# A change to a kernel

A Trainium2 kernel in raw Bass. Each change is traced through the code before it is run; then its result is given, and at the end why.

## The inputs

From the reference program:

~~~python
D_MODEL = 1024
BATCH = 1
SEQ = 256
DEPTH = 2
GRID_W = 64
CTX_LEN = 256
N_MIXERS = 3
D_FF = 4 * D_MODEL
DEEPNORM_ALPHA = (2 * DEPTH) ** 0.25
DEEPNORM_BETA = (8 * DEPTH) ** -0.25
LN_EPS = 1e-5
RMS_EPS = 1e-6
GLA_HEADS = 4
GLA_DK = D_MODEL // 2
GLA_DV = D_MODEL
GLA_HK = GLA_DK // GLA_HEADS
GLA_HV = GLA_DV // GLA_HEADS
GLA_RANK = 16
GLA_GATE_NORM = 16.0
GLA_CHUNK = 64
GLA_IN = 2 * GLA_DK + 2 * GLA_DV + 2 * GLA_RANK
SSD_DI = 2 * D_MODEL
SSD_HEADDIM = 64
SSD_HEADS = SSD_DI // SSD_HEADDIM
SSD_GROUPS = 8
SSD_REP = SSD_HEADS // SSD_GROUPS
SSD_STATE = 128
SSD_CONV = 5
SSD_CHUNK = 64
SSD_GN = SSD_GROUPS * SSD_STATE
SSD_CONV_DIM = SSD_DI + 2 * SSD_GN
SSD_IN = SSD_DI + SSD_CONV_DIM + 2 * SSD_HEADS
HY_ORDER = 2
HY_SHORT = 3
HY_EMB = 33
HY_FW = 64
HY_DECAY_TARGET = 1e-2
HY_FAST_DECAY = 0.3
HY_SLOW_DECAY = 1.5
HY_FILTER_GAIN = 0.05
HEAD_DIM = 64
ROPE_BASE = 10000.0
EPS = 1e-6
NEG_INF = -1e30
Q_BLOCK = 128
NA_HEADS = 8
NA_WIN_R = 8
NA_WIN_C = 16
def setup_inputs(seed=0):
    out = dict(first_inputs(seed))
    for name, value in second_inputs(seed + 1).items():
        if name != "x":
            out[name + "_2"] = value
    return out
def setup_inputs(seed=0):
    import zlib
    import numpy as np
    out = dict(_drawn_inputs(seed))
    spreads = {}
    factors = {'gla_b_a2': 5.122,
     'gla_norm': 8.0,
     'ssd_conv_b': 8.0,
     'ssd_d': 8.0,
     'ssd_norm': 8.0,
     'na_rpb_2': 8.0,
     'na_q_g_2': 8.0,
     'na_k_g_2': 8.0,
     'mla_cq_g_2': 8.0,
     'mla_ckv_g_2': 6.794,
     'mla_q_g_2': 8.0,
     'mla_k_g_2': 8.0,
     'diff_q_g_2': 8.0,
     'diff_k_g_2': 8.0,
     'diff_lk1_2': 5.045,
     'diff_lq2_2': 8.0,
     'diff_lk2_2': 3.063,
     'diff_subln_g_2': 3.768}
    for name, (base, spread) in spreads.items():
        noise = np.random.default_rng([zlib.crc32(name.encode()), seed]).standard_normal(out[name].shape)
        drawn = base * np.exp(spread * noise) if base else spread * noise
        out[name] = __import__('jax').numpy.asarray(drawn.astype(out[name].dtype))
    for name, factor in factors.items():
        out[name] = (out[name] * factor).astype(out[name].dtype)
    return out
~~~

## The kernel

This version passes the check below. Parts that the changes do not touch are left out, as marked.

~~~python
import math
from contextlib import ExitStack, contextmanager, nullcontext
import concourse.bass as bass
from concourse import mybir
from concourse.alu_op_type import AluOpType as ALU
F32 = mybir.dt.float32
F32R = mybir.dt.float32r
U8 = mybir.dt.uint8
ACT = mybir.ActivationFunctionType
AX_X = mybir.AxisListType.X
P = 128
D = 1024
KD = D // P
NCTX = 256
NLAT = 256
T = NCTX + NLAT
TT = T // P
CTX, LAT, ALL = (0, NCTX), (NCTX, T), (0, T)
ROW = 64
NCH = T // ROW
DEPTH = 2
# ... lines 22 to 25 left out
GH, GDK, GDV = 4, 128, 256
# ... lines 27 to 35 left out
NAH, MLH, DFH = 8, 8, 4
MQK, MNOPE, MROPE = 96, 64, 32
QL, KVL = 384, 256
BANKS = (0, 1, 2, 3)
RAW = 4
RING = 4
SLOT = 1024
VK = SLOT // 512
VS = KD // VK
FIRST = 3
# ... lines 46 to 51 stand in the diff
SHARED = {"halves_ready": "unit_scaled", "rank_rounded": "hat_edges", "norm_summed": "tables_made", "roped": "hat_factors", "mixed_gated": "maps_combined", "mixed_squared": "rows_final", "power_added": "rows_ready", "vectors_added": "unit_made", "group_summed": "unit_scaled", "group_turned": "top_made", "group_flat": "top_ready",
          "group_copied": "prob_ready", "group_biased": "prob_scaled", "group_shifted": "prob_turned",
          "second_made": "layer_normed", "tile_weighed": "rows_turned", "weighed_added": "rows_final", "weights_squared": "maps_combined", "power_ready": "slabs_in_0_3", "power_rates": "slabs_in_0_4", "power_spread": "values_mixed", "pairs_ready": "slabs_in_0_0", "second_copied": "scaled", "slabs_in_1_0": "values_mixed",
# ... lines 55 to 58 left out
QUAD = 32
# ... lines 60 to 63 left out
class Build:
# ... lines 65 to 86 left out
        self.joint = None
    def sem(self, name):
        name = SHARED.get(name, name)
        if name not in self.sems:
            self.sems[name] = self.ctx.enter_context(self.nc.semaphore(name))
            self.total[name] = self.base[name] = 0
        return self.sems[name]
    def tick(self, name, by=1):
        sem = self.sem(name)
        self.total[SHARED.get(name, name)] += by * self.times
        return sem
    def nth(self, name, n):
        self.sem(name)
        return self.base[SHARED.get(name, name)] + n
# ... lines 101 to 110 left out
        self.joint = None
    def plan(self, phase, sources, ends, engine, low=None, banks=BANKS, narrow=()):
        first, t0 = len(self.slots), len(self.tiles)
        for n, (src, kt, w) in enumerate(sources):
            part = low if isinstance(low, str) or low is None else low[n]
# ... lines 116 to 131 left out
                self.release.append(("product_done", len(self.tiles)))
# ... lines 133 to 146 left out
        _, kt, w, _ = self.slots[n]
        return self.wslots[:, n % RAW, 0:kt * w].rearrange("p (k w) -> p k w", k=kt)
    def part(self, buffer, n):
        _, kt, w, _ = self.slots[n]
# ... lines 151 to 156 left out
    def low(self, n):
        return self.paired(self.whi_r, n)[:, :, 1, :] if self.slots[n][2] == QUAD else self.part(self.wlo_r, n)
    def stream(self, sp, phase, ahead=False):
        first, count, _, _ = self.phases[phase]
# ... lines 161 to 175 left out
    def weights_split(self, n):
        return self.sem(f"weights_split_{self.slots[n][3]}"), self.split_nth[n]
# ... lines 178 to 188 left out
    def split_weights(self, engine, name, upto):
        upto = min(upto, len(self.slots) - 1)
        for n in range(self.next_split[name], upto + 1):
            if self.slots[n][3] == name:
                engine.wait_ge(self.sem("weights_rounded"), self.round_nth[n])
                engine.tensor_tensor(self.low(n), self.slot(n), self.high(self.whi, n), ALU.subtract)\
                    .then_inc(self.tick(f"weights_split_{name}"), 1)
        self.next_split[name] = max(self.next_split[name], upto + 1)
    def last_slot(self, g):
        return self.tiles[g][0]
    def passes(self, n, cols, parts):
        hi, lo = self.part(self.whi_r, n), self.part(self.wlo_r, n)
        out = []
        for k in range(self.slots[n][1]):
            xh, xl = parts(k)
            out += [(hi[:, k, cols], xh), (hi[:, k, cols], xl), (lo[:, k, cols], xh)]
        return out
# ... lines 206 to 212 left out
    def input(self, cols):
        return lambda k: (self.UH_r[:, k, cols[0]:cols[1]], self.UL_r[:, k, cols[0]:cols[1]])
    def evacuated(self, g):
        _, engine, nth = self.tiles[g]
        return self.sem(f"evacuated_{engine}"), nth + 1
    def reads_out(self, g):
        return self.tick(f"evacuated_{self.tiles[g][1]}")
    def bank(self, g):
        return self.psum[:, self.banks[g][0], :]
# ... lines 222 to 224 left out
    def product(self, pe, g, out_of, pairs, first=True, last=True, frees=True):
        if first:
            self.wait_bank(pe, g)
        for i, (l, r) in enumerate(pairs):
            ins = pe.matmul(out_of(self.bank(g)), l, r, start=first and i == 0, stop=last and i == len(pairs) - 1,
                            skip_group_check=not (first and last))
        if last:
            ins.then_inc(self.tick("product_done"), 1)
        elif frees:
            ins.then_inc(self.tick("weights_used"), 1)
    def first_products(self, pe, n, g, cols, beside=None):
# ... lines 236 to 241 left out
            pe.wait_ge(self.sem("input_split"), self.nth("input_split", k + 1))
# ... lines 243 to 253 left out
                pe.wait_ge(self.sem("input_split"), self.nth("input_split", k + 1))
# ... lines 255 to 265 left out
    def products(self, pe, phase, j, cols, parts):
        s0, _, t0, _ = self.phases[phase]
        pe.wait_ge(*self.weights_split(s0 + j))
        self.product(pe, t0 + j, lambda x: x[:, cols[0]:cols[1]], self.passes(s0 + j, slice(0, P), parts))
# ... lines 270 to 279 left out
        s0, _, t0, _ = self.phases[phase]
        n, g0 = s0 + s, t0 + s // VS * TT
# ... lines 282 to 286 left out
    def first_products_by_token(self, pe, phase, beside):
        s0, _, t0, _ = self.phases[phase]
# ... lines 289 to 294 left out
            pe.wait_ge(self.sem("input_split"), self.nth("input_split", 1))
# ... lines 296 to 301 left out
        for s in range(VS):
# ... lines 303 to 307 left out
            for i in range(VK):
# ... lines 309 to 311 left out
                pe.wait_ge(self.sem("input_split"), self.nth("input_split", k + 1))
                for j in range(TT):
                    xh, xl = self.tokens(k, j)
                    self.product(pe, t0 + j, lambda x: x, [(xh, hi[:, i, :]), (xl, hi[:, i, :]), (xh, lo[:, i, :])],
                                 first=k == 0, last=k == KD - 1, frees=i == VK - 1 and j == TT - 1)
# ... lines 317 to 330 left out
        b.psum = ctx.enter_context(nc.psum_tensor("psum", [P, 8, 512], F32))
        b.wslots = b.sb(ctx, "wslots", [P, RAW, SLOT])
        b.eps = b.sb(ctx, "eps", [P, 2])
# ... lines 334 to 338 left out
        b.H2 = b.sb(ctx, "h2", [P, KD, T])
        b.ident = b.sb(ctx, "ident", [P, P])
        b.snake = b.sb(ctx, "snake", [P, P])
        b.ones = b.sb(ctx, "ones", [P, P])
        b.half_ones = b.sb(ctx, "half_ones", [P, P])
        b.cols = b.sb(ctx, "cols", [P, 5, P])
        b.mod1 = b.sb(ctx, "mod1", [P, DEPTH, 48, 2])
        b.mod2 = b.sb(ctx, "mod2", [P, DEPTH, 24, 2])
        b.small = b.sb(ctx, "small", [P, 2 * AM])
# ... lines 348 to 373 left out
C_ADAB, C_DTB, C_ALOG = (2, 0), (2, 96), (2, 97)
# ... lines 375 to 379 left out
def make_plan(b):
# ... lines 381 to 389 left out
    def feature_major(phase, w, engine="act", low="pool", banks=BANKS, narrow=()):
        s = tiles(w, KD)
        b.plan(phase, s, [1] * len(s), engine, low, banks, narrow)
    def token_major(phase, w, low="pool"):
# ... lines 394 to 424 left out
    z0, g0 = 3744, 5280
    def mix(l, r):
        a, u = g0 + r * D, d["w_br_2"][l, r]
        gate = tiles(d["w_in_2"][l][:, a:a + D], KD)
        pairs = [x for i in range(KD // 2) for x in (gate[2 * i], gate[2 * i + 1],
                                                     (u[:, 2 * i * P:2 * (i + 1) * P], BW // P, 2 * P))]
        b.plan(f"mix{l}_{r}", pairs, [1, 1, 2] * (KD // 2), ["act", "act", "dve"] * (KD // 2), "dve",
               MIX_BANKS if r < 2 else BANKS, range(len(pairs)) if l == DEPTH - 1 else ())
# ... lines 433 to 439 stand in the diff
        s = [x for a, e in ((1536, 1920), (1920, 2176), (2208 - QUAD, 2208), (z0 + BW, z0 + 2 * BW)) for x in tiles(w[:, a:e], KD)]
        b.plan(f"latent{l}", s, [1] * len(s), ["dve"] * RANKS + ["act"] * (len(s) - RANKS), "pool", LATENT_BANKS,
               (0, 1, 2, *range(RANKS + 1, len(s))) if own else ())
# ... lines 443 to 453 left out
def ada_step(b, pe, phase, i, bank, own=False):
    s0, _, t0, _ = b.phases[phase]
    r, k = divmod(i, KD)
    blk = 1 if phase == "ada_scan" else 0
    if k == 0 and r and not own:
        pe.wait_ge(*b.evacuated(t0 + r - 1))
# ... lines 460 to 463 left out
        ins = pe.matmul(b.psum[32 * q:32 * q + 32, bank, :], b.ada_c[:, blk, k, :],
                        b.slot(n)[:, 0, q % 2 * 512:(q % 2 + 1) * 512], start=k == 0, stop=k == KD - 1,
                        skip_group_check=True)
        if q % 2 and not (k == KD - 1 and q == 3):
            ins.then_inc(b.tick("weights_used"), 1)
    if k == KD - 1:
        ins.then_inc(b.tick("product_done"), 1)
def ada_copy(b, act, phase, r, bank):
    g = b.phases[phase][2] + r
    act.wait_ge(b.sem("product_done"), g + 1)
    act.wait_ge(b.sem("vectors_turned"), ADA_ROUND[phase] + r)
    act.activation(b.ada_flat[:], b.psum[:, bank, :], ACT.Copy).then_inc(b.reads_out(g), 1)
def ada_turn(b, pe, phase, r, bank):
    pe.wait_ge(*b.evacuated(b.phases[phase][2] + r))
    for t in range(4):
        ins = pe.transpose(b.psum[:, bank, t * P:(t + 1) * P], b.ada_flat[:, t * P:(t + 1) * P], b.ident[:])
# ... lines 480 to 482 left out
def ada_finish(b, engine, r, src):
# ... lines 484 to 487 left out
    bias = b.cols[:, where[0], where[1] + m0:where[1] + m0 + AM].rearrange("p (q t) -> p q t", q=4)
# ... lines 489 to 501 left out
        elif not blk and vec in (2, 5):
            engine.tensor_scalar(v, v, 1.0 / ALPHA, None, ALU.mult).then_inc(b.tick("vectors_shifted"), 1)
class VectorSums:
# ... lines 505 to 507 left out
        self.SUM, self.TURNED = banks
# ... lines 509 to 524 left out
    def add(self, dve, m):
# ... lines 526 to 528 left out
        A = len(self.accs)
# ... lines 530 to 532 left out
        for v in range(2):
            acc, c = self.accs[g % A][:, 2 * v:2 * v + 2, :], b.ada_c[:, self.vectors[g][0], k, v:v + 1]
# ... lines 535 to 565 left out
        src = self.b.psum[:, self.TURNED, :].rearrange("p (t v h w) -> p h t v w", t=4, v=2, h=2)
# ... lines 567 to 586 left out
        bias = b.cols[:, where[0], at:at + KD].rearrange("p (h t) -> p h t", h=2).unsqueeze(3).broadcast_to([P, 2, KD // 2, 2])
# ... lines 588 to 596 left out
        elif not blk and vec in (2, 5):
            engine.tensor_scalar(v, v, 1.0 / ALPHA, None, ALU.mult)
def idle_work(b, pe, bank, n, w=4):
    for _ in range(n):
        pe.matmul(b.psum[:, bank, 0:w * P], b.ident[:], b.ones[:].unsqueeze(1).broadcast_to([P, w, P]), start=True, stop=True)
# ... lines 602 to 693 left out
            act.wait_ge(b.sem("product_done"), g + 1)
# ... lines 695 to 701 left out
        src = b.psum[:, self.TURNED[z], 0:2 * P].rearrange("p (t a c w) -> p a c t w", t=2, a=2, c=2)
        bias = b.cols[:, C_ADAB[0], C_ADAB[1]:C_ADAB[1] + 2 * KD]
# ... lines 704 to 785 left out
        scale = b.cols[:, C_ADAB[0], C_ADAB[1] + KD:C_ADAB[1] + 2 * KD]
# ... lines 787 to 797 left out
        engine.wait_ge(b.sem("input_split"), b.nth("input_split", k - 1))
# ... lines 799 to 804 left out
        ins = dve.tensor_scalar(b.raw[:, k % 2, a:e], b.H1[:, k, a:e], b.mod1[:, l, sc + k, v:v + 1],
                                b.mod1[:, l, sh + k, v:v + 1], ALU.mult, ALU.add)
# ... lines 807 to 815 left out
def residual(b, dve, l, gate, seg, g, m, rate=None, ahead=AHEAD):
    b.split_weights(dve, "dve", b.last_slot(g) + ahead)
    dve.wait_ge(b.sem("product_done"), g + 1)
    src = b.bank(g)
    if rate is not None:
        src, (a, e) = rate[1], seg
# ... lines 822 to 828 left out
        ins = dve.scalar_tensor_tensor(b.H1[:, m, a:e], src[:, a:e], b.mod1[:, l, gate * KD + m, v:v + 1],
                                       b.H1[:, m, a:e], ALU.mult, ALU.add)
    ins.then_inc(b.reads_out(g), 1)
class LayerSums:
    SHIFT, SUM, SQUARES = 4, 5, 6
    RING = 4
    def __init__(self, b, st, l, gate, seg, g0, late, rate=None, sq=None, acc=None):
        self.b, self.l, self.gate, self.seg, self.g0, self.late = b, l, gate, seg, g0, late
        self.n = seg[1] - seg[0]
        self.shift = b.sb(st, "ln_shift", [P, self.n])
        self.sq = b.sb(st, "ln_sq", [P, self.RING, self.n]) if sq is None else sq
        self.acc = b.sb(st, "ln_acc", [P, 2, self.n]) if acc is None else acc[:, :, 0:self.n]
        self.rate = None if rate is None else (rate[:], b.sb(st, "ln_scaled", [P, T]))
    def tile(self, m):
        return self.b.H1[:, m, self.seg[0]:self.seg[1]]
# ... lines 844 to 889 left out
        def add_square(m):
            if m >= 2:
                dve.wait_ge(b.sem("squares_summed"), b.nth("squares_summed", m - 1))
            dve.wait_ge(b.sem("tile_squared"), b.nth("tile_squared", m + 1))
            dve.tensor_tensor(self.acc[:, 1, :], self.sq[:, 0, :] if m == 1 else self.acc[:, 1, :], self.sq[:, m % self.RING, :],
                              ALU.add).then_inc(b.tick("squares_summed"), 1)
# ... lines 896 to 922 left out
        super().__init__(b, st, l, gate, seg, g0, late, sq=sq, acc=acc)
        self.w0 = (2 * l + 1) * KD
# ... lines 925 to 985 left out
        def add_square(m):
            if m >= 2:
                dve.wait_ge(b.sem("squares_summed"), b.nth("squares_summed", m - 1))
            dve.wait_ge(b.sem("tile_squared"), b.nth("tile_squared", m + 1))
            dve.tensor_tensor(self.acc[:, 1, :], self.sq[:, 0, :] if m == 1 else self.acc[:, 1, :], self.sq[:, m % self.RING, :],
                              ALU.add).then_inc(b.tick("squares_summed"), 1)
# ... lines 992 to 1019 left out
    act.activation(x, x, ACT.Identity, bias=column(b, C_LNB, w), scale=column(b, C_LNG, w)).then_inc(b.tick("layer_normed"), 1)
def layer_norm_stage(b, l, i, seg, follow, room=None, bring=None):
    a, e = seg
    n = e - a
    nt = n // P
    MEAN, SUM, SQUARES, RATE = 4, 5, 6, 7
    parts = [(v, x) for v, x in enumerate((LAT, CTX)) if seg == ALL or v == 0]
    w0 = (2 * l + i) * KD
    st = ExitStack()
    with st:
        stat = b.sb(st, "ln_stat", [P, 3, TT])
# ... lines 1031 to 1034 left out
        def tile(k):
            return b.H1[:, k, a:e]
        with b.stage() as block:
            @block.sync
            def _(sp):
                if bring:
                    bring(sp)
                b.load(sp, follow[2] + RING + RAW - 1)
            @block.tensor
            def _(pe):
                def spread(bank, row):
                    for t in range(nt):
                        ins = pe.transpose(b.psum[:, bank, t * P:(t + 1) * P], stat[:, row, t:t + 1].broadcast_to([P, P]), b.ident[:])
                    return ins
                pe.wait_ge(b.sem("mean_ready"), b.nth("mean_ready", 1))
                spread(MEAN, 0).then_inc(b.tick("mean_spread"), 1)
                pe.wait_ge(b.sem("rates_ready"), b.nth("rates_ready", 1))
# ... lines 1052 to 1061 left out
                    act.wait_ge(b.sem("scaled"), b.nth("scaled", k + 1))
# ... lines 1063 to 1074 left out
                    dve.tensor_tensor(tile(k), tile(k), b.psum[:, RATE, 0:n], ALU.mult).then_inc(b.tick("scaled"), 1)
# ... lines 1076 to 1084 left out
                dve.wait_ge(b.sem("deviation_ready"), b.nth("deviation_ready", 1))
# ... lines 1086 to 1088 left out
                dve.wait_ge(b.sem("rate_spread"), b.nth("rate_spread", 1))
# ... lines 1090 to 1109 left out
def layer_input_norm(b):
    a, e = LAT
    nt = NLAT // P
    MEAN, SUM, SQUARES, RATE, POWER = 4, 5, 6, 7, 5
    n0, _, g0, _ = b.phases["na_qk0"]
    w0 = 3 * KD
# ... lines 1116 to 1118 left out
        stat = b.sb(st, "in_stat", [P, 9, 2])
# ... lines 1120 to 1124 left out
        def tile(k):
            return b.H1[:, k, a:e]
        with b.stage() as block:
            @block.sync
            def _(sp):
                b.load(sp, n0 + RING + RAW - 1)
            @block.tensor
            def _(pe):
                def spread(bank, src):
                    for t in range(nt):
                        ins = pe.transpose(b.psum[:, bank, a + t * P:a + (t + 1) * P], src[:, t:t + 1].broadcast_to([P, P]),
                                           b.ident[:])
                    return ins
# ... lines 1138 to 1140 left out
                pe.wait_ge(b.sem("rates_ready"), b.nth("rates_ready", 1))
# ... lines 1142 to 1153 left out
                    act.wait_ge(b.sem("scaled"), b.nth("scaled", k + 1))
# ... lines 1155 to 1180 left out
                    dve.tensor_tensor(tile(k), tile(k), b.psum[:, RATE, a:e], ALU.mult).then_inc(b.tick("scaled"), 1)
# ... lines 1182 to 1184 left out
                        dve.wait_ge(b.sem("input_split"), b.nth("input_split", k - 1))
# ... lines 1186 to 1205 left out
                dve.wait_ge(b.sem("deviation_ready"), b.nth("deviation_ready", 1))
                dve.reciprocal(var, var).then_inc(b.tick("rates_ready"), 1)
                dve.wait_ge(b.sem("rates_ready"), b.nth("rates_ready", 1))
# ... lines 1209 to 1214 left out
                dve.wait_ge(b.sem("deviation_ready"), b.nth("deviation_ready", 2))
                dve.reciprocal(power, power).then_inc(b.tick("power_rates"), 1)
                dve.wait_ge(b.sem("rate_spread"), b.nth("rate_spread", 1))
# ... lines 1218 to 1254 left out
        u0, _, t0, _ = b.phases[f"ffn{l}_up0"]
# ... lines 1256 to 1395 left out
            def _(pool):
                if second:
                    for g in range(len(vectors.vectors)):
                        vectors.finish(pool, g, True)
                else:
                    sums.pool_weights(pool)
# ... lines 1402 to 1520 left out
            def _(pool):
                front.pool(pool)
                pool.memset(wa[:], 0.0).then_inc(b.tick("padded"), 1)
                pool.memset(reset[:], 1.0).then_inc(b.tick("reset_ready"), 1)
                pool.wait_ge(b.sem("reset_ready"), b.nth("reset_ready", 1))
                pool.memset(reset[:].rearrange("p (c r) -> p c r", r=P)[:, :, 0:1], 0.0).then_inc(b.tick("reset_ready"), 1)
# ... lines 1527 to 1677 left out
def gla_core(b, qk, v, cum, oT, stat):
    d = b.dram
    qT, kT = qk[:, :, 0, :], qk[:, :, 1, :]
    INV = 1.0 / GATE_NORM
# ... lines 1682 to 1742 left out
            def _(sp):
                sp.wait_ge(b.sem("vectors_added"), b.nth("vectors_added", 0))
                sp.wait_ge(b.sem("gate_summed"), b.nth("gate_summed", 0))
                sp.dma_start(wide_masks, d["c_gla_masks"].rearrange("p (z n k) -> p z n k", z=2, k=P))\
                    .then_inc(b.tick("masks_in", 16), 16)
                sp.dma_start(diag2[:], d["c_diag2"]).then_inc(b.tick("masks_in", 16), 16)
                b.stream(sp, "ada_core")
# ... lines 1750 to 1959 left out
            def _(pool):
                def finish_vectors(r):
                    pool.wait_ge(b.sem("vectors_copied"), b.nth("vectors_copied", r + 1))
                    ada_finish(b, pool, 1 + r, vec)
                for r in range(2):
                    finish_vectors(r)
# ... lines 1966 to 2065 left out
            def _(sp):
                b.stream(sp, "gla_out")
# ... lines 2068 to 2168 left out
def ssd_project(b, xs, bt, bT, cT, z, s, tok, dskip, rows, pick, unit, hide):
    d = b.dram
    R = 2 * SH
# ... lines 2172 to 2189 left out
            def _(sp):
                sp.dma_start(dskip[:], d["ssd_d"][0:1, :].broadcast_to([P, SH]))\
                    .then_inc(b.tick("scan_constants_in", 16), 16)
                for phase in ("ssd_dt", "ssd_z", "ssd_xbc"):
                    b.stream(sp, phase)
# ... lines 2195 to 2217 left out
            def _(pool):
                b.split_weights(pool, "pool", x0 + xn - 1)
# ... lines 2220 to 2345 left out
    def spread(ap):
        return ap.unsqueeze(2).broadcast_to([P, SH, SHD])
# ... lines 2348 to 2365 left out
            def _(sp):
                b.stream(sp, "ada_scan")
# ... lines 2368 to 2587 left out
def ssd_out(b, y, yh, yl, power):
# ... lines 2589 to 2591 left out
    with st:
# ... lines 2593 to 2598 left out
        with b.stage() as block:
            w0, _, wt, wn = b.phases["ssd_out"]
            SUM = 4
            @block.sync
            def _(sp):
                b.stream(sp, "ssd_out")
            @block.tensor
            def _(pe):
                def passes(s):
                    k0 = s % 2 * KD
                    return b.passes(w0 + s, slice(0, P), lambda k: (yh_r[:, k0 + k, :], yl_r[:, k0 + k, :]))
                def first_product(f):
# ... lines 2611 to 2614 left out
                    b.product(pe, wt, lambda x: x[:, NCTX:T], passes(s)[3 * k:3 * k + 3], first=f == 0, last=f == NF - 1,
                              frees=k == KD - 1)
# ... lines 2617 to 2630 left out
            def _(act):
# ... lines 2632 to 2643 left out
                act.activation(rate[:], b.psum[:, SUM, 0:NLAT], ACT.Sqrt, bias=b.eps[:, 1:2], scale=1.0 / SDI)\
                    .then_inc(b.tick("deviation_ready"), 1)
# ... lines 2646 to 2652 left out
                last = b.last_slot(wt + wn - 1)
# ... lines 2654 to 2658 left out
            def _(dve):
# ... lines 2660 to 2675 left out
                dve.wait_ge(b.sem("deviation_ready"), b.nth("deviation_ready", 1))
                dve.reciprocal(rate[:], rate[:]).then_inc(b.tick("rates_ready"), 1)
                dve.wait_ge(b.sem("rates_ready"), b.nth("rates_ready", 1))
                sums.vector(dve)
def attention_layer(b, l, out):
    last = l == DEPTH - 1
    seg = LAT if last else ALL
    st = ExitStack()
    with st:
        o = b.sb(st, "att_o", [P, 3, BW // P, T])
        with ExitStack() as heads:
# ... lines 2687 to 2693 stand in the diff
            with ExitStack() as latent:
                at = b.nc.sbuf_base
# ... lines 2696 to 2706 left out
                with ExitStack() as fill:
                    attend_pairs(b, l, 1, n, last, MixFill(b, fill, l, 0, seg, o))
            project_heads(b, l, "diff", seg, {**m, "z": o[:, 2]})
# ... lines 2710 to 2722 stand in the diff
        stat = b.sb(st, "in_stat", [P, TT])
        raw = b.sb(st, "in_raw", [P, 2, NLAT])
        with b.stage() as block:
            @block.sync
            def _(sp):
# ... lines 2728 to 2758 stand in the diff
                    (c, d), v, k = units[u]
# ... lines 2760 to 2779 stand in the diff
    if n >= 2:
        pe.wait_ge(b.sem("deviation_ready"), b.nth("deviation_ready", n - 1))
    w = cols[1] - cols[0]
    pe.matmul(b.psum[0:rows, 4 + n % 2, 0:w], ones, sq[0:rows, n % 2, 0:w], start=True, stop=True)\
        .then_inc(b.tick("square_added"), 1)
def square_for_norm(b, pool, n, g, x, sq, rows, cols):
    pool.wait_ge(*b.evacuated(g))
# ... lines 2787 to 2789 left out
    pool.tensor_tensor(sq[0:rows, n % 2, 0:w], x, x, ALU.mult).then_inc(b.tick("squared"), 1)
def deviation_for_norm(b, act, n, rstd, rows, cols, width):
# ... lines 2792 to 2795 left out
    act.activation(rstd[0:rows, n % 2, 0:w], b.psum[0:rows, 4 + n % 2, 0:w], ACT.Sqrt,
                         bias=b.eps[0:rows, 1:2], scale=1.0 / width).then_inc(b.tick("deviation_ready"), 1)
def scale_for_norm(b, dve, n, x, rstd, rows, cols, gain):
    w = cols[1] - cols[0]
    r = rstd[0:rows, n % 2, 0:w]
    dve.wait_ge(b.sem("deviation_ready"), b.nth("deviation_ready", n + 1))
    dve.reciprocal(r, r).then_inc(b.tick("dve_step"), 1)
# ... lines 2803 to 2819 left out
def project_heads(b, l, kind, seg, m):
    d = b.dram
    rope = kind == "diff"
    gains = (C_NAQ, C_NAK) if kind == "na" else (C_DFQ, C_DFK)
    st = ExitStack()
    with st:
        sq = b.sb(st, "head_sq", [P, 2, T])
        rstd = b.sb(st, "head_rstd", [P, 2, T])
        if rope:
            tab = b.sb(st, "rope_tab", [P, 2, NLAT])
            turn = b.sb(st, "rope_turn", [P, P])
# ... lines 2831 to 2836 stand in the diff
            return (m["q"] if n < 4 else m["k"])[:, n % 4, NCTX:T]
        with b.stage() as block:
            q0, _, qt, _ = b.phases[f"{kind}_qk{l}"]
            v0, _, vt, _ = b.phases[f"{kind}_v{l}"]
            z0, _, zt, _ = b.phases[f"{kind}_z{l}"]
            @block.sync
            def _(sp):
                if rope:
                    sp.wait_ge(b.sem("scores_ready"), b.nth("scores_ready", 0))
                    sp.dma_start(tab[:], d["c_rope_diff"]).then_inc(b.tick("rope_in", 16), 16)
                    sp.dma_start(turn[:], d["c_turn_diff"]).then_inc(b.tick("rope_in", 16), 16)
                for x in ("qk", "v", "z"):
                    b.stream(sp, f"{kind}_{x}{l}")
            @block.gpsimd
            def _(pool):
                for n in range(8):
                    b.split_weights(pool, "pool", q0 + n + AHEAD)
                    square_for_norm(b, pool, n, qt + n, tile(n), sq, P, cols[n])
                b.split_weights(pool, "pool", z0 + 3 + AHEAD)
# ... lines 2856 to 2873 stand in the diff
                        if j == 0:
                            pe.wait_ge(b.sem("rope_in"), b.nth("rope_in", 32))
                            pe.wait_ge(b.sem("lam_products"), b.nth("lam_products", 1))
                            pe.wait_ge(b.sem("deviation_ready"), b.nth("deviation_ready", 8))
# ... lines 2878 to 2882 left out
            def _(act):
# ... lines 2884 to 2892 stand in the diff
                for n in range(5, 8):
                    deviation_for_norm(b, act, n, rstd, P, cols[n], 64)
                b.round_weights(act, v0 + VS - 1 + AHEAD)
                for j in range(TT):
                    act.wait_ge(b.sem("product_done"), vt + j + 1)
                    act.activation(m["v"][:, j, :], b.bank(vt + j), ACT.Copy).then_inc(b.reads_out(vt + j), 1)
                if rope:
                    act.wait_ge(*b.evacuated(sum(b.phases[f"mix{l}_0"][2:]) - 1))
                for j in range(4):
                    b.round_weights(act, b.last_slot(zt + j) + AHEAD)
                    act.wait_ge(b.sem("product_done"), zt + j + 1)
                    act.activation(m["z"][:, j, seg[0]:seg[1]], b.bank(zt + j)[:, seg[0]:seg[1]], ACT.Silu)\
                        .then_inc(b.reads_out(zt + j), 1)
# ... lines 2906 to 2909 left out
            def _(dve):
                if rope:
# ... lines 2912 to 2917 stand in the diff
                    dve.wait_ge(b.sem("rope_in"), b.nth("rope_in", 32))
# ... lines 2919 to 2931 left out
def project_latent(b, l, seg, m, c):
# ... lines 2933 to 2939 left out
    units = [("q", j) for j in (latent if seg == LAT else latent + context)]
# ... lines 2941 to 2946 left out
    with st:
        room = b.H1[:].rearrange("p k t -> p (k t)")
        x = room[:, 0:3 * MLH * MQK].rearrange("p (i h c) -> p i h c", i=3, h=MLH)
        sq = room[:, 3 * MLH * MQK:5 * MLH * MQK].rearrange("p (i n) -> p i n", i=2)
# ... lines 2951 to 2955 left out
        pairs = b.sb(st, "mla_pairs", [2 * QUAD, MROPE])
# ... lines 2957 to 2969 left out
        def halves(y):
# ... lines 2971 to 2978 left out
            def _(sp):
                sp.wait_ge(b.sem("square_added"), b.nth("square_added", 0))
                sp.dma_start(tab[:], d["c_rope_mla"]).then_inc(b.tick("rope_in", 16), 16)
                sp.dma_start(turn[:], d["c_turn_mla"]).then_inc(b.tick("rope_in", 16), 16)
                for y in ("uq", "ukv"):
                    b.stream(sp, f"mla_{y}{l}")
# ... lines 2985 to 3214 left out
def attend_pairs(b, l, r, m, last, fill):
# ... lines 3216 to 3218 left out
    PAIRS = 4
# ... lines 3220 to 3632 left out
def attend_maps(b, l, m, last, fill):
# ... lines 3634 to 3653 left out
    with st:
# ... lines 3655 to 3661 left out
        with b.stage() as block:
            @block.sync
            def _(sp):
                b.load(sp, fill.end + RAW - 1)
# ... lines 3666 to 3729 left out
            def _(act):
                def exps(n):
                    for a in range(2):
# ... lines 3733 to 3735 left out
                        act.activation(prob[:, n % 2, a, 0:keys(n)], b.psum[:, SCORE[a], 0:keys(n)], ACT.Exp,
                                       bias=top[:, n % 2, a, 1:2], scale=scale, accum_out=den[:, n % 2, a:a + 1])\
# ... lines 3738 to 3759 left out
            def _(pool):
                fill.pool(pool, 0, fill.steps)
            @block.vector
            def _(dve):
# ... lines 3764 to 3792 left out
                def subnorm(gq):
                    dve.wait_ge(b.sem("deviation_ready"), b.nth("deviation_ready", gq + 1))
                    x = ss[:, gq, :]
                    dve.reciprocal(x, x).then_inc(b.tick("dve_step"), 1)
# ... lines 3797 to 3825 left out
def merge(b, l, seg, o, out):
# ... lines 3827 to 3829 left out
    with st:
# ... lines 3831 to 3833 left out
        oh = b.sb(st, "merge_o_hi", [P, BW // P, T])
        ol = b.sb(st, "merge_o_lo", [P, BW // P, T])
# ... lines 3836 to 3842 stand in the diff
            final = b.sb(st, "final", [P, KD, NLAT])
            tok = b.sb(st, "out_tokens", [P, 2, D])
            PIECES = ((0, 4), (4, KD - 1), (KD - 1, KD))
        with b.stage() as block:
            first = b.phases[f"mix{l}_2"][0]
            w0, _, wt, _ = b.phases[f"merge{l}"]
# ... lines 3849 to 3860 left out
            def _(pe):
# ... lines 3862 to 3864 left out
                def turn(j):
                    pe.wait_ge(*b.evacuated(wt + j))
                    if j >= 4:
                        pe.wait_ge(b.sem("tile_copied"), b.nth("tile_copied", j - 3))
# ... lines 3869 to 3891 stand in the diff
                act.wait_ge(b.sem("gated"), b.nth("gated", 0))
# ... lines 3893 to 3895 left out
                for j in range(KD):
                    if j < KD - 1:
                        act.wait_ge(b.sem("branch_added"), b.nth("branch_added", j + 1))
                    else:
                        act.wait_ge(b.sem("last_added"), b.nth("last_added", 1))
# ... lines 3901 to 3905 left out
                for j in range(KD):
                    b.round_weights(act, w0 + j + AHEAD)
                    if not norm:
# ... lines 3909 to 3918 stand in the diff
            @block.gpsimd
            def _(pool):
                for t in range(2 * KD - 1):
                    mix_pool(b, pool, l, 2, t, seg, y, tmp)
                if norm:
                    b.split_weights(pool, "pool", w0 + KD + FIRST - 1)
            @block.vector
            def _(dve):
                b.split_weights(dve, "dve", first + 1)
                split_branch(b, dve, o, oh, ol_r, 2, seg, 1)
                def split_sum(j):
                    dve.wait_ge(b.sem("input_rounded"), b.nth("input_rounded", j + 1))
                    dve.tensor_tensor(b.UL_r[:, j, a:e], y[:, j, a:e], b.UH[:, j, a:e], ALU.subtract)\
                        .then_inc(b.tick("input_split"), 1)
# ... lines 3933 to 3938 left out
                dve.wait_ge(*b.evacuated(b.phases[f"mix{l}_2"][2] + 2 * KD - 1))
                dve.tensor_tensor(y[:, j, a:e], y[:, j, a:e], tmp[:, j % 2, a:e], ALU.add).then_inc(b.tick("last_added"), 1)
                for j in range(KD - 3, KD):
                    split_sum(j)
                def add_square(j):
                    dve.wait_ge(b.sem("norm_squared"), b.nth("norm_squared", j + 1))
                    if j == 0:
                        ins = dve.tensor_copy(acc[:], sq[:, 0, :])
                    else:
                        dve.wait_ge(b.sem("norm_added"), b.nth("norm_added", j))
                        ins = dve.tensor_tensor(acc[:], acc[:], sq[:, j % 2, :], ALU.add)
# ... lines 3950 to 3960 stand in the diff
                                               for w in (final[:, j, :], x, y2))
                                if odd:
# ... lines 3963 to 3969 stand in the diff
    with st:
        tok = b.sb(st, "out_tokens", [P, 2, D])
# ... lines 3972 to 3998 left out
            def _(sp):
                sp.wait_ge(b.sem("output_ready"), b.nth("output_ready", 4))
                sp.dma_start(out[0].rearrange("(t p) n -> p t n", p=P), tok[:]).then_inc(b.tick("stored", 16), 16)
                for name, ap in (dump(b) if dump else {}).items():
                    sp.dma_start(b.dram[name], ap).then_inc(b.tick("stored", 16), 16)
                sp.wait_ge(b.sem("stored"), b.all("stored"))
# ... lines 4005 to 4072 left out
~~~

## The check

Each version is built for the chip and then run in the instruction-level simulator with its race detector on. The run must end, and the outputs must be finite and agree with the reference within bounds. A version can fail by a data race, a semaphore race, a deadlock, NaN or inf, wrong values, a read of memory that it has not written, or a refusal by the build. The simulator fills memory that was never written with NaN and refuses most reads of bytes that still belong to an earlier tile.

## Change 1, to the kernel above

~~~diff
--- before.py
+++ after.py
@@ -46,6 +46,7 @@
 CONTEXT_FIRST = 5
 AHEAD = 3
 MIX_BANKS = (1, 2, 3)
+NORM_BANKS = (5, 7)
 LATENT_BANKS = (1, 2)
 RANKS = (QL + KVL) // P
 AM = 2 * SLOT // P
@@ -433,7 +434,7 @@
     for l in range(DEPTH):
         w = d["w_in_2"][l]
         own = l == DEPTH - 1
-        feature_major(f"na_qk{l}", w[:, 0:1024], low="pool" if own else ["dve"] * RING + ["pool"] * (KD - RING),
+        feature_major(f"na_qk{l}", w[:, 0:1024], low=["dve" if n < RING and not own or FIRST <= n <= RING + 1 and own else "pool" for n in range(KD)],
                       narrow=range(4) if own else ())
         token_major(f"na_v{l}", w[:, 1024:1536])
         feature_major(f"na_z{l}", w[:, z0:z0 + BW], narrow=range(4) if own else ())
@@ -2687,7 +2688,7 @@
             qk = b.sb(heads, "att_qk", [P, 2 * BW // P, T])
             m = {"q": qk[:, 0:BW // P], "k": qk[:, BW // P:], "v": b.sb(heads, "att_v", [P, TT, BW])}
             if l:
-                input_norm(b, l)
+                input_norm(b, l, m["q"])
             else:
                 layer_input_norm(b)
             project_heads(b, l, "na", seg, {**m, "z": o[:, 0]})
@@ -2710,13 +2711,11 @@
             with ExitStack() as fill:
                 attend_maps(b, l, {**m, "z": o[:, 2], "rows": o[:, 0, 0], "squares": o[:, 0, 1]}, last, MixFill(b, fill, l, 1, seg, o))
         merge(b, l, seg, o, out)
-def input_norm(b, l):
+def input_norm(b, l, q):
     n0, _, g0, _ = b.phases[f"na_qk{l}"]
-    SUM, RATE = 5, 6
-    parts = [(LAT, 0)] if l == 0 else [(LAT, 0), (CTX, 1)]
-    a, e = LAT if l == 0 else ALL
-    nt = (e - a) // P
-    units = [(part, v, k) for part, v in parts for k in range(KD)]
+    RATE = 6
+    halves = [(LAT, 0, NORM_BANKS[0]), (CTX, 1, NORM_BANKS[1])]
+    units = [(cols, v, k) for cols, v, _ in halves for k in range(KD)]
     st = ExitStack()
     with st:
         b.sb(st, "heads_room", [P, 4, T])
@@ -2728,31 +2727,30 @@
                 b.load(sp, n0 + RING + RAW - 1)
             @block.tensor
             def _(pe):
-                def spread():
-                    pe.wait_ge(b.sem("rates_ready"), b.nth("rates_ready", 1))
-                    for t in range(nt):
-                        ins = pe.transpose(b.psum[:, RATE, a + t * P:a + (t + 1) * P], stat[:, t:t + 1].broadcast_to([P, P]),
-                                           b.ident[:])
+                for v, ((c, d), _, _) in enumerate(halves):
+                    pe.wait_ge(b.sem("rates_ready"), b.nth("rates_ready", v + 1))
+                    for t in range(c // P, d // P):
+                        ins = pe.transpose(b.psum[:, RATE, t * P:(t + 1) * P], stat[:, t:t + 1].broadcast_to([P, P]), b.ident[:])
                     ins.then_inc(b.tick("rate_spread"), 1)
-                if l == 0:
-                    b.part_products(pe, n0, g0, CTX, [CONTEXT_FIRST], True, False)
-                    spread()
-                    b.part_products(pe, n0, g0, CTX, range(CONTEXT_FIRST + 1, KD), True, False)
-                    b.part_products(pe, n0, g0, LAT, range(KD), False, True)
-                else:
-                    spread()
-                    b.first_products(pe, n0, g0, [LAT] * FIRST)
+                idle_work(b, pe, 4, 4, 2)
+                b.first_products(pe, n0, g0, [LAT] * FIRST)
             @block.scalar
             def _(act):
-                if l:
-                    act.wait_ge(b.sem("norm_summed"), b.nth("norm_summed", 0))
-                act.activation(stat[:, 0:nt], b.psum[:, SUM, 0:nt], ACT.Sqrt, bias=b.eps[:, 1:2], scale=1.0 / D)\
-                    .then_inc(b.tick("deviation_ready"), 1)
-                b.round_weights(act, n0 + RING - 1)
+                for v, ((c, d), _, bank) in enumerate(halves):
+                    act.wait_ge(b.sem("norm_summed"), b.nth("norm_summed", v - 1))
+                    x = slice(c // P, d // P)
+                    act.activation(stat[:, x], b.psum[:, bank, x], ACT.Sqrt, bias=b.eps[:, 1:2], scale=1.0 / D)\
+                        .then_inc(b.tick("deviation_ready"), 1)
                 for u, ((c, d), v, k) in enumerate(units):
                     act.wait_ge(b.sem("scaled"), b.nth("scaled", u + 1))
                     act.activation(b.UH_r[:, k, c:d], raw[:, u % 2, :], ACT.Identity, bias=b.mod2[:, l, k, v:v + 1])\
                         .then_inc(b.tick("input_rounded"), 1)
+                    if u == 1:
+                        b.round_weights(act, n0 + RING - 1)
+                    if u == KD + 2:
+                        act.wait_ge(b.sem("product_done"), g0 + 1)
+                        act.activation(q[:, 0, LAT[0]:LAT[1]], b.bank(g0)[:, LAT[0]:LAT[1]], ACT.Copy).then_inc(b.reads_out(g0), 1)
+                        b.round_weights(act, n0 + RING)
             @block.vector
             def _(dve):
                 def split(u):
@@ -2760,20 +2758,24 @@
                     dve.wait_ge(b.sem("input_rounded"), b.nth("input_rounded", u + 1))
                     dve.scalar_tensor_tensor(b.UL_r[:, k, c:d], raw[:, u % 2, :], b.mod2[:, l, k, v:v + 1], b.UH[:, k, c:d],
                                              ALU.add, ALU.subtract).then_inc(b.tick("input_split"), 1)
-                dve.wait_ge(b.sem("deviation_ready"), b.nth("deviation_ready", 1))
-                dve.reciprocal(stat[:, 0:nt], stat[:, 0:nt]).then_inc(b.tick("rates_ready"), 1)
-                dve.wait_ge(b.sem("rate_spread"), b.nth("rate_spread", 1))
+                for v, ((c, d), _, _) in enumerate(halves):
+                    x = stat[:, c // P:d // P]
+                    dve.wait_ge(b.sem("deviation_ready"), b.nth("deviation_ready", v + 1))
+                    dve.reciprocal(x, x).then_inc(b.tick("rates_ready"), 1)
                 for u, ((c, d), v, k) in enumerate(units):
+                    if k == 0:
+                        dve.wait_ge(b.sem("rate_spread"), b.nth("rate_spread", v + 1))
                     if u >= 2:
                         dve.wait_ge(b.sem("input_split"), b.nth("input_split", u - 1))
                     dve.scalar_tensor_tensor(raw[:, u % 2, :], b.H2[:, k, c:d], b.mod2[:, l, KD + k, v:v + 1],
                                              b.psum[:, RATE, c:d], ALU.mult, ALU.mult).then_inc(b.tick("scaled"), 1)
+                    if u == KD:
+                        b.split_weights(dve, "dve", n0 + RING - 1)
+                    if u == KD + 4:
+                        b.split_weights(dve, "dve", n0 + RING)
                     if u:
                         split(u - 1)
                 split(len(units) - 1)
-            @block.gpsimd
-            def _(pool):
-                b.split_weights(pool, "pool", n0 + RING - 1)
 def sum_for_norm(b, pe, n, ones, sq, cols):
     rows = ones.shape[0]
     pe.wait_ge(b.sem("squared"), b.nth("squared", n + 1))
@@ -2831,6 +2833,8 @@
             tmp = b.sb(st, "rope_tmp", [P, 2, NLAT])
             prod = b.sb(st, "lam_prod", [64, 2])
         cols = [seg] * 4 + [ALL] * 4
+        joint = kind == "na" and l == DEPTH - 1
+        lag = 3 if joint else 2
         def tile(n):
             return (m["q"] if n < 4 else m["k"])[:, n % 4, cols[n][0]:cols[n][1]]
         def latents(n):
@@ -2856,18 +2860,24 @@
             @block.tensor
             def _(pe):
                 for n in range(8):
-                    if n == 4 and not rope:
+                    if n == 4 and not rope and not joint:
                         pe.wait_ge(b.sem("input_split"), b.nth("input_split", 0))
                     if rope and b.banks[qt + n][0] == 0:
                         pe.wait_ge(b.sem("gated"), b.nth("gated", 0))
-                    if rope or n >= FIRST:
+                    if joint and n == 4:
+                        pairs = b.passes(q0 + n, slice(0, P), b.input(ALL))
+                        pe.wait_ge(*b.weights_split(q0 + n))
+                        for k in range(KD):
+                            pe.wait_ge(b.sem("input_split"), b.nth("input_split", k + 1 - KD))
+                            b.product(pe, qt + n, lambda x: x, pairs[3 * k:3 * k + 3], first=k == 0, last=k == KD - 1, frees=False)
+                    elif rope or n >= FIRST:
                         b.products(pe, f"{kind}_qk{l}", n, cols[n], b.input(cols[n]))
-                    if n >= 2:
-                        sum_for_norm(b, pe, n - 2, b.half_ones[:], sq, cols[n - 2])
+                    if n >= lag:
+                        sum_for_norm(b, pe, n - lag, b.half_ones[:], sq, cols[n - lag])
                 for s in range(VS):
                     b.products_by_token(pe, f"{kind}_v{l}", s, b.tokens)
-                    if s < 2:
-                        sum_for_norm(b, pe, 6 + s, b.half_ones[:], sq, cols[6 + s])
+                    if s < lag:
+                        sum_for_norm(b, pe, 8 - lag + s, b.half_ones[:], sq, cols[8 - lag + s])
                 for j in range(4):
                     b.products(pe, f"{kind}_z{l}", j, seg, b.input(seg))
                     if rope:
@@ -2884,9 +2894,10 @@
                 b.round_weights(act, q0 + 1)
                 for n in range(8):
                     b.round_weights(act, b.last_slot(qt + n) + AHEAD)
-                    act.wait_ge(b.sem("product_done"), qt + n + 1)
-                    act.activation(tile(n), b.bank(qt + n)[:, cols[n][0]:cols[n][1]], ACT.Copy)\
-                        .then_inc(b.reads_out(qt + n), 1)
+                    if n or not joint:
+                        act.wait_ge(b.sem("product_done"), qt + n + 1)
+                        act.activation(tile(n), b.bank(qt + n)[:, cols[n][0]:cols[n][1]], ACT.Copy)\
+                            .then_inc(b.reads_out(qt + n), 1)
                     if n >= 3:
                         deviation_for_norm(b, act, n - 3, rstd, P, cols[n - 3], 64)
                 b.round_weights(act, v0 + VS - 1)
@@ -2912,6 +2923,8 @@
                     c = b.cols[0:64, C_LAM[0], C_LAM[1]:C_LAM[1] + 8].rearrange("p (a b l) -> p a b l", a=2, b=2)
                     dve.tensor_tensor(prod[:], c[:, :, 0, l], c[:, :, 1, l], ALU.mult)\
                         .then_inc(b.tick("lam_products"), 1)
+                if joint:
+                    b.split_weights(dve, "dve", q0 + RING + 1)
                 for n in range(8):
                     scale_for_norm(b, dve, n, tile(n), rstd, P, cols[n], column(b, gains[n // 4], l))
                 if rope:
@@ -3836,7 +3849,7 @@
         oh_r, ol_r = oh[:].bitcast(F32R), ol[:].bitcast(F32R)
         norm = l < DEPTH - 1
         if norm:
-            SUM = 5
+            HALVES = ((LAT, NORM_BANKS[0]), (CTX, NORM_BANKS[1]))
             sq = b.sb(st, "norm_sq", [P, 2, T])
             acc = b.sb(st, "norm_acc", [P, T])
         else:
@@ -3869,23 +3882,36 @@
                     for t in range(2):
                         ins = pe.transpose(b.psum[:, 4 + j % 4, t * P:(t + 1) * P], final[:, j, t * P:(t + 1) * P], b.ident[:])
                     ins.then_inc(b.tick("tile_turned"), 1)
+                def token_sums(src, first):
+                    for h, ((c, d), bank) in enumerate(HALVES):
+                        if not first:
+                            pe.wait_ge(b.sem("norm_squared"), b.nth("norm_squared", KD + h))
+                        for t in range(c // P, d // P):
+                            ins = pe.matmul(b.psum[:, bank, t:t + 1], src[:, t * P:(t + 1) * P], b.ones[:, 0:1],
+                                            start=first and t == c // P, stop=not first and t == d // P - 1, skip_group_check=True)
+                        if not first:
+                            ins.then_inc(b.tick("norm_summed"), 1)
+                def last_product():
+                    g = wt + KD - 1
+                    pe.wait_ge(*b.weights_split(w0 + KD - 1))
+                    pairs = b.passes(w0 + KD - 1, slice(0, P), b.input(seg))
+                    b.product(pe, g, lambda x: x[:, a:e], pairs[0:18], last=False, frees=False)
+                    pe.wait_ge(b.sem("norm_added"), b.nth("norm_added", KD - 1))
+                    token_sums(acc, True)
+                    b.product(pe, g, lambda x: x[:, a:e], pairs[18:], first=False)
                 for j in range(FIRST, KD):
-                    b.products(pe, f"merge{l}", j, seg, b.input(seg))
+                    if norm and j == KD - 1:
+                        last_product()
+                    else:
+                        b.products(pe, f"merge{l}", j, seg, b.input(seg))
                     if not norm:
                         for i in range(FIRST) if j == FIRST else (j - 1,):
                             turn(i)
                 if not norm:
                     turn(KD - 1)
                 if norm:
-                    pe.wait_ge(b.sem("norm_added"), b.nth("norm_added", KD - 1))
-                    for t in range(TT):
-                        pe.matmul(b.psum[:, SUM, t:t + 1], acc[:, t * P:(t + 1) * P], b.ones[:, 0:1],
-                                  start=t == 0, stop=False, skip_group_check=True)
-                    pe.wait_ge(b.sem("norm_squared"), b.nth("norm_squared", KD))
-                    for t in range(TT):
-                        ins = pe.matmul(b.psum[:, SUM, t:t + 1], sq[:, (KD - 1) % 2, t * P:(t + 1) * P], b.ones[:, 0:1],
-                                        start=False, stop=t == TT - 1, skip_group_check=True)
-                    ins.then_inc(b.tick("norm_summed"), 1)
+                    idle_work(b, pe, 4, 3, 2)
+                    token_sums(sq[:, (KD - 1) % 2, :], False)
             @block.scalar
             def _(act):
                 mix_scalar(b, act, l, 2, 0, seg, sig)
@@ -3909,10 +3935,18 @@
                         for i in range(FIRST) if j == FIRST + 1 else (j - 2,) if j > FIRST + 1 else ():
                             copy(i)
                     else:
-                        act.wait_ge(*b.evacuated(wt + j))
                         if j >= 2:
                             act.wait_ge(b.sem("norm_added"), b.nth("norm_added", j - 1))
-                        act.activation(sq[:, j % 2, :], b.H2[:, j, :], ACT.Square).then_inc(b.tick("norm_squared"), 1)
+                        if j < KD - 1:
+                            act.wait_ge(*b.evacuated(wt + j))
+                            act.activation(sq[:, j % 2, :], b.H2[:, j, :], ACT.Square).then_inc(b.tick("norm_squared"), 1)
+                            continue
+                        act.activation(b.small[:, 30:31], b.eps[:, 1:2], ACT.Sqrt)
+                        act.wait_ge(b.sem("last_added"), b.nth("last_added", 2))
+                        for (c, d), _ in HALVES:
+                            if (c, d) == CTX:
+                                act.wait_ge(*b.evacuated(wt + j))
+                            act.activation(sq[:, j % 2, c:d], b.H2[:, j, c:d], ACT.Square).then_inc(b.tick("norm_squared"), 1)
                 if not norm:
                     copy(KD - 2)
                     copy(KD - 1)
@@ -3950,11 +3984,15 @@
                     ins.then_inc(b.tick("norm_added"), 1)
                 for j in range(KD):
                     b.split_weights(dve, "dve", b.last_slot(wt + j) + AHEAD)
+                    if norm and j == KD - 1:
+                        add_square(j - 1)
                     dve.wait_ge(b.sem("product_done"), wt + j + 1)
                     for v, (s, t) in enumerate((LAT, CTX)):
                         x, y2, gain = b.bank(wt + j)[:, s:t], b.H2[:, j, s:t], b.mod2[:, l, 2 * KD + j, v:v + 1]
                         if norm:
                             ins = dve.scalar_tensor_tensor(y2, x, gain, y2, ALU.mult, ALU.add)
+                            if j == KD - 1 and v == 0:
+                                ins.then_inc(b.tick("last_added"), 1)
                         elif v == 0:
                             for odd in range(2):
                                 row, x2, y3 = (w.rearrange("p (t i r) -> p t i r", i=2, r=ROW)[:, :, odd, :]
@@ -3963,7 +4001,7 @@
                                     row = row[:, :, ::-1]
                                 ins = dve.scalar_tensor_tensor(row, x2, gain, y3, ALU.mult, ALU.add)
                     ins.then_inc(b.reads_out(wt + j), 1)
-                    if norm and j:
+                    if norm and 0 < j < KD - 1:
                         add_square(j - 1)
 def store_stage(b, src, out, dump):
     st = ExitStack()
~~~

### Trace

1. The hunks, in order.
 - `NORM_BANKS = (5, 7)` is new.
 - The layer 1 `na_qk` low-part split moves slots 3..5 from pool to DVE.
 - `input_norm` takes `q` and works in two halves: LAT in bank 5, CTX in bank 7, with one `RATE = 6`. PE spreads per half and idles in bank 4. ACT takes square roots per half and copies tile `g0` early. DVE splits slots n0+3 and n0+4. The pool block goes.
 - `project_heads` gains `joint` and `lag = 3`, runs n=4 k by k, skips the ACT copy for n=0, and splits to q0+5 on DVE.
 - `merge` gains `token_sums`, `last_product`, halved squares with `last_added` 2, a dummy Sqrt into `small[:, 30:31]`, and `add_square(6)` moved earlier.

2. Who splits na_qk1 slots 0..2 now that the `input_norm` pool block is gone? They stay "pool". The merge pool runs `b.split_weights(pool, "pool", w0 + KD + FIRST - 1)`, slot w0+10, which is n0+2 if na_qk1 follows merge0 in the plan (that order is left out). Slot 3: ACT rounds it at u=1 and DVE splits it at u=8. Slot 4: ACT rounds it at u=10, DVE splits it at u=12. Slot 5: DVE splits it in `project_heads`. Slots 6 and 7 go to pool there. Each split waits on `weights_rounded`, and every slot has an owner.

3. Can the new ACT wait at u=10 lock up? It needs `product_done` g0+1, which needs LAT splits 1..8. DVE issues `split(7)` at u=8, after splitting slot 3, whose rounding ACT did at u=1. DVE at u=12 waits for slot 4's rounding. ACT emits that after unit 10 and after `g0`'s product, and neither needs DVE's unit 12. No cycle appears.

4. Merge counts. `norm_added` 7 comes from `add_square(6)`, now run before DVE waits for product wt+7. It needs `norm_squared` 7, which needs only the evacuation of wt+6. PE issues pairs 0:18 of 24, waits for `norm_added` 7, sums acc, then issues 18:24. There is no circular wait. ACT's last squares raise `norm_squared` to 8 and 9, matching `KD + h`. Their WAR on `sq[:, 1]` is closed by `norm_added` 6, from `add_square(5)`. `last_added` goes 1, then 2 at the LAT instruction of j=7; both increments are DVE's, in order.

5. Accumulation bits. In bank 5, t=2 starts and t=3 does not; bank 7 starts at t=0. The Trainium skill's PSUM page says a start clears the bits of the whole bank in the quadrants written, so t=3 and t=1 overwrite and the second pass adds. The product in progress sits in banks 0..3 and the idle matmuls in 4. Nothing clears these sums midway. The interrupted product keeps `start` only on its first pair.

6. Norm counts across the boundary: two increments in merge, so `nth("norm_summed", v - 1)` is the LAT sum for v=0 and both for v=1. ACT reads bank 5 while PE may still write bank 7: separate banks. Could `stat[:, 2:4]`, written after only the first sum, lie over merge's `sq`? The allocations at 3831 to 3833 are left out, so this stays undecided. `small` has 2*16 = 32 columns, so column 30 is inside.

7. `project_heads`. At n=4, `nth("input_split", k + 1 - KD)` is the count after 8+k+1 splits of `input_norm`, which is CTX tile k. `lag = 3`: sums 0..4 run at n=3..7, and 5, 6, 7 at s=0..2, with VS=4. ACT's deviation n-3 follows product n, and PE issues that sum after product n; PE's product n+1 needs ACT's evacuation n-3 only. The early copy covers `q[:, 0, 256:512]`, which is `tile(0)` for seg LAT, and `reads_out(g0)` is ticked once. These counts agree.

8. Now the spread of the rates. PE runs, for v=0 and v=1, `pe.wait_ge(... "rates_ready", v + 1)`, then transposes into `b.psum[:, RATE, t * P:(t + 1) * P]`, then ticks `rate_spread`. v=0 writes bank 6 columns 256..511. v=1 writes bank 6 columns 0..255. DVE performs both reciprocals first, raising `rates_ready` to 1 and 2, and then at u=0 waits for `rate_spread` 1 only. It goes on to read `b.psum[:, RATE, c:d]`, bank 6 columns 256..511, for u=0..7. At u=8 it waits for `rate_spread` 2.

9. Does anything order PE's v=1 transposes with DVE's reads at u=0..7? PE's condition is `rates_ready` 2, from a DVE reciprocal that precedes those reads. DVE's condition for u=0 is `rate_spread` 1, which precedes the v=1 transposes. Neither side waits on the other. The bytes are disjoint, 1024 to 2047 against 0 to 1023 of the 2 KiB bank, but all 128 partitions and the same bank are touched. The Trainium skill's PSUM page states that a TensorE write and a VectorE read in one bank and quadrant collide even at disjoint columns, and that guarding must be by bank and quadrant.

10. Could timing keep them apart? `rates_ready` 2 fires as the second reciprocal completes. PE then starts the CTX transposes while DVE, whose `rate_spread` 1 has probably come already, starts its first 256-column read. The two begin close together, so overlap is the expected case. The removed code made one `rate_spread` tick after all the transposes and DVE waited for that, so its reads followed every write to bank 6.

11. Bank reuse afterwards: `sum_for_norm` n=1 writes bank 5 after ACT's read, ordered by `rates_ready`. Bank 4 holds only idle matmuls before sum 0, all on PE. These close.

12. Weighing: deadlock, counts and values hold in the printed lines, and the `stat` overlay is undecided. The standing fault is bank 6 in `input_norm`, a PE write unordered with a DVE read on every schedule. The remaining doubt is whether the check treats disjoint columns of a bank as a conflict. The forecast is a PSUM bank conflict, reported as a data race.

Verdict before the run: it fails with a data race (chance of passing: 27 in 100).

### Result

The version failed with a data race.

~~~text
PsumBankConflict: PSUM bank conflict (core 0): DVE READ(psum) and the earlier PE WRITE(psum) both use PSUM bank 6, partitions 0-31, and nothing orders them: the earlier instruction is PE instruction #9611 and engine DVE is only synchronized with PE instructions through #9609.
Prior Instruction I-20393 :  PE Matmult out=[dt.float32@psum_set+3200:[[4096, 128], [1, 128]]] in=[dt.float32@ident_set:[[128, 128], [1, 128]], dt.float32@in_stat_1_set+1:[[4, 128], [0, 128]]] start_tensor_calc=True stop_tensor_calc=True is_transpose=True tile_size=(128, 128) tile_position=(0, 0)  update:S[rate_spread]++1
Current Instruction I-20537 : DVE TensorScalarPtr wait:S[rate_spread]>=9 out=[dt.float32@in_raw_1_set:[[512, 128], [1, 256]]] in=[dt.float32@h2_set+256:[[4096, 128], [1, 256]], dt.float32@mod2_set+64:[[96, 128], [1, 1]], dt.float32@psum_set+3328:[[4096, 128], [1, 256]]] op0=AluOpType.mult reverse0=False op1=AluOpType.mult reverse1=False apply_transpose=False is_tensor_scalar_addr=False is_scalar_tensor_tensor=True is_tensor_tensor_scan=False negate_second_output=False  update:S[scaled]++1
~~~

## Trying a fix

Step 9 found this fault. PE #9611 writes from 3200 = 6*512 + 128, the second CTX transpose; DVE I-20537 reads from 3328 = 6*512 + 256, unit 0. `rate_spread` >= 9 covers PE only through #9609, the last LAT transpose. Separate banks keep the halves unordered; `RATE + v` supplies them.

~~~diff
--- before.py
+++ after.py
@@ -2731,5 +2731,5 @@
                     pe.wait_ge(b.sem("rates_ready"), b.nth("rates_ready", v + 1))
                     for t in range(c // P, d // P):
-                        ins = pe.transpose(b.psum[:, RATE, t * P:(t + 1) * P], stat[:, t:t + 1].broadcast_to([P, P]), b.ident[:])
+                        ins = pe.transpose(b.psum[:, RATE + v, t * P:(t + 1) * P], stat[:, t:t + 1].broadcast_to([P, P]), b.ident[:])
                     ins.then_inc(b.tick("rate_spread"), 1)
                 idle_work(b, pe, 4, 4, 2)
@@ -2769,5 +2769,5 @@
                         dve.wait_ge(b.sem("input_split"), b.nth("input_split", u - 1))
                     dve.scalar_tensor_tensor(raw[:, u % 2, :], b.H2[:, k, c:d], b.mod2[:, l, KD + k, v:v + 1],
-                                             b.psum[:, RATE, c:d], ALU.mult, ALU.mult).then_inc(b.tick("scaled"), 1)
+                                             b.psum[:, RATE + v, c:d], ALU.mult, ALU.mult).then_inc(b.tick("scaled"), 1)
                     if u == KD:
                         b.split_weights(dve, "dve", n0 + RING - 1)
~~~

LAT rates stay in bank 6 and CTX rates go to bank 7. The CTX sums there are read by ACT before `deviation_ready` 2, hence before `rates_ready` 2 and the transposes. DVE reads bank 7 only after `rate_spread` 2, and the printed heads stage uses banks 4 and 5. No count or allocation changes. The main risk is a hidden fault later, in the k by k product or an overlay; a pass is likely. Chance of passing: 85 in 100.

The patched version passed the check.

The run confirms the cure in the simulator: CTX rates in bank 7 no longer share a bank with DVE's LAT reads (the patched version was not run on a chip). No wait is added, so PE's CTX transposes may still overlap those reads; nothing of the change is given up. Waiting for `rate_spread` 2 before unit 0 would also mend it, at the price of that overlap. The run passed both hunks together.

## Why change 1 failed

The rule is that PSUM is guarded by bank and quadrant, not by bytes. It comes from the Trainium skill's PSUM page, which reports collisions measured on trn2 at disjoint columns. By that page, where the accesses overlap a chip raises an error and the reads mostly return wrong data (this version was not run on one). Before the change, one tick after all the transposes protected these reads.

The trace in hindsight. The forecast was right. Steps 8 and 9 decided it.

Step 7 has one false line: "PE's product n+1 needs ACT's evacuation n-3 only." With four banks in `BANKS`, and n and n+4 sharing a bank if tiles rotate evenly, product n+1 needs evacuation n-3, but PE also waits on other things before it: `weights_split`, and for sums from n=2 `deviation_ready`. Its finding of agreement stands. Step 4 has a like slip: `norm_squared` 7 needs more than "only the evacuation of wt+6", since ACT at j=6 also waits for `norm_added` 5, from `add_square(4)`; DVE issues that earlier, so no circular wait follows.

Step 2 rested on left-out plan order and step 6 on left-out allocations. The patched version keeps those lines and passed, so in the simulator neither doubt was a fault. The doubt in step 12 about disjoint columns is settled by the message.

To carry over. When one wait over a PSUM bank is split into per-half waits, check that no engine reads the first half while TensorE still writes the second in the same bank; disjoint columns do not separate them, different banks or different quadrants do.
